# A change to a kernel

A Trainium2 kernel in Tile. Each change is traced through the code before it is run; then its result is given, and at the end why.

## The inputs

From the reference program:

~~~python
D_MODEL = 1024
BATCH = 1
SEQ = 256
DEPTH = 2
N_MEM = 256
D_FF = 2816
EPS = 1e-6
GLA_HEADS = 4
GLA_DK = D_MODEL // 2 // GLA_HEADS
GLA_DV = D_MODEL // GLA_HEADS
GLA_GATE_RANK = 16
GLA_GATE_TAU = 16.0
GLA_CHUNK = 64
MLA_HEADS = 8
MLA_Q_RANK = 384
MLA_KV_RANK = 256
MLA_NOPE = 128
MLA_ROPE = 64
MLA_DV = 128
ROPE_BASE = 10000.0
Q_BLOCK = 128
MEM_HEADS = 4
MEM_DH = 128
MEM_Q_WIDTH = MEM_HEADS * MEM_DH
MIX_WIDTH = D_MODEL + MEM_Q_WIDTH
GLA_WIDTHS = (GLA_HEADS * GLA_DK, GLA_HEADS * GLA_DK, GLA_HEADS * GLA_DV,
              GLA_GATE_RANK, GLA_HEADS * GLA_DV, MEM_Q_WIDTH)
GLA_IN = sum(GLA_WIDTHS)
GLA_SPLITS = tuple(int(c) for c in np.cumsum(GLA_WIDTHS)[:-1])
MLA_WIDTHS = (MLA_Q_RANK, MLA_KV_RANK, MLA_ROPE, MEM_Q_WIDTH)
MLA_IN = sum(MLA_WIDTHS)
MLA_SPLITS = tuple(int(c) for c in np.cumsum(MLA_WIDTHS)[:-1])
N_GLA = (DEPTH + 1) // 2
N_MLA = DEPTH // 2
RET_HEADS = 4
RET_QK_DIM = 128
RET_V_DIM = 256
MLSTM_HEADS = 4
MLSTM_QK_DIM = 128
def setup_inputs(seed=0):
    out = dict(first_inputs(seed))
    for name, value in second_inputs(seed + 1).items():
        if name != "x":
            out[name + "_2"] = value
    return out
def setup_inputs(seed=0):
    import zlib
    import numpy as np
    out = dict(_drawn_inputs(seed))
    spreads = {}
    factors = {'ffn1_norm': 3.849,
     'ffn2_norm': 5.106,
     'mix_norm': 2.693,
     'mem_norm': 8.0,
     'memq_norm': 8.0,
     'memk_norm': 8.0,
     'gla_b_alpha': 2.801,
     'gla_out_norm': 5.767,
     'mla_q_norm': 8.0,
     'mla_kv_norm': 8.0,
     'mla_qn_norm': 8.0,
     'mla_qr_norm': 8.0,
     'mla_kn_norm': 8.0,
     'mla_kr_norm': 8.0,
     'b_merge_2': 8.0,
     'conv_b_2': 8.0,
     'ret_norm_g_2': 26.29,
     'mlstm_norm_g_2': 190.991}
    for name, (base, spread) in spreads.items():
        noise = np.random.default_rng([zlib.crc32(name.encode()), seed]).standard_normal(out[name].shape)
        drawn = base * np.exp(spread * noise) if base else spread * noise
        out[name] = __import__('jax').numpy.asarray(drawn.astype(out[name].dtype))
    for name, factor in factors.items():
        out[name] = (out[name] * factor).astype(out[name].dtype)
    return out
~~~

## The kernel

This version passes the check below. Parts that the changes do not touch are left out, as marked.

~~~python
import math
from collections import deque
from contextlib import ExitStack
import numpy as np
import concourse.bass as bass
import concourse.tile as tile
from concourse import mybir
F32 = mybir.dt.float32
F32R = mybir.dt.float32r
I32 = mybir.dt.int32
AF = mybir.ActivationFunctionType
ALU = mybir.AluOpType
AX = mybir.AxisListType
PSUM = bass.MemoryType.PSUM
P = 128
T = 256
D = 1024
KD = D // P
# ... lines 19 to 23 left out
def pack(w, nk, fw):
    k, f = w.shape
    kt = k // P
    a = w.reshape(kt // nk, nk, P, f // fw, fw).transpose(3, 0, 2, 1, 4)
    return np.ascontiguousarray(a).reshape(-1, P, nk * fw)
# ... lines 29 to 53 left out
    same = (r[:, None] // 64) == (r[None, :] // 64)
# ... lines 55 to 80 left out
def arrays_of(a):
# ... lines 82 to 84 left out
    vec = []
# ... lines 86 to 88 left out
        vec.append(m.astype(np.float32, copy=False))
    for i in range(2):
        for n in ("ffn1_norm", "ffn2_norm", "mix_norm", "mem_norm", "memq_norm", "memk_norm"):
            put(f"{n}{i}", cols(a[n][i]))
        for b, s in ((1, "ffn1"), (2, "ffn2")):
            d[f"gu{b}_{i}"] = swiglu_chunks(a[f"{s}_w_gate"][i], a[f"{s}_w_up"][i], 0)
            d[f"dn{b}_{i}"] = pack(a[f"{s}_w_down"][i], 11, P)
        wkv = a["mem_w_kv"][i]
        d[f"mk_{i}"] = pack(wkv[:, :512], KD, 256)
        d[f"mv_{i}"] = pack(wkv[:, 512:], 4, 512)
# ... lines 99 to 106 stand in the diff
    d["g_v"] = pack(w[:, 1024:2048], 4, 512)
    d["g_r"] = pack(w[:, 2064:3088], KD, 256)
    d["qm_0"] = pack(w[:, 3088:3600], KD, 256)
    sel = np.zeros((48, NH, P), np.float32)
# ... lines 111 to 157 left out
    d["vec"] = np.ascontiguousarray(np.concatenate(vec, axis=1))
    d.update({"c_" + k: v for k, v in constants().items()})
    return d, off
def plan():
    o = []
# ... lines 163 to 171 stand in the diff
    return o
def build(tc, I, out, off, upto=None, dbg=None):
    nc = tc.nc
    ctx = ExitStack()
    with ctx:
        cst = ctx.enter_context(tc.tile_pool(name="cst", bufs=1))
        rawp = ctx.enter_context(tc.tile_pool(name="rawp", bufs=3))
        hlp = ctx.enter_context(tc.tile_pool(name="hlp", bufs=3))
        ap = ctx.enter_context(tc.tile_pool(name="ap", bufs=1))
        pp = ctx.enter_context(tc.tile_pool(name="pp", bufs=4, space=PSUM))
        ctx.enter_context(tc.manual_schedule())
        uid = [0]
# ... lines 184 to 190 stand in the diff
            return tl([P, T], "k1", dt, name)
        def k2(name="t", dt=F32):
            return tl([P, 2, T], "k2", dt, name)
        def k4(name="t", dt=F32):
            return tl([P, 4, T], "k4", dt, name)
        def small(n, name="s"):
            return tl([P, n], "sm" if n <= 8 else "sx", F32, name)
        def acc(name="acc"):
            return pp.tile([P, 512], F32, tag="acc", name=nm(name))
        def ps(name="ps"):
            return pp.tile([P, 512], F32, tag="ps", name=nm(name))
        mm = nc.tensor.matmul
        def act(o, i, func=AF.Copy, scale=1.0, bias=0.0, accum=None):
            if accum is None:
                nc.scalar.activation(o, i, func, scale=scale, bias=bias)
            else:
                nc.scalar.activation(o, i, func, scale=scale, bias=bias, accum_out=accum)
        def tt(o, a, b, op):
            nc.vector.tensor_tensor(out=o, in0=a, in1=b, op=op)
        def mul(o, a, b):
            tt(o, a, b, ALU.mult)
        def add(o, a, b):
            tt(o, a, b, ALU.add)
        def sub(o, a, b):
            tt(o, a, b, ALU.subtract)
        def stt(o, a, s, b, op0, op1):
            nc.vector.scalar_tensor_tensor(out=o, in0=a, scalar=s, in1=b, op0=op0, op1=op1)
        def ts(o, a, s1, op0, s2=None, op1=None):
            if s2 is None:
                nc.vector.tensor_scalar(out=o, in0=a, scalar1=s1, scalar2=None, op0=op0)
            else:
                nc.vector.tensor_scalar(out=o, in0=a, scalar1=s1, scalar2=s2, op0=op0, op1=op1)
# ... lines 223 to 237 left out
        S = stream
        def load_to(i):
            while S.loaded <= min(i, len(order) - 1):
                name, c = order[S.loaded]
                src = I[name][c]
                n = src.shape[1]
                t = rawp.tile([P, 2048], F32, tag="raw", name=nm("raw"))
                if S.loaded > 4 and late:
                    nc.sync.dma_start(*late.popleft())
                if S.loaded == 0:
                    for q in range(4):
                        nc.sync.dma_start(t[:, q * n // 4:(q + 1) * n // 4], src[:, q * n // 4:(q + 1) * n // 4])
                else:
                    nc.sync.dma_start(t[:, :n], src)
                S.raw[S.loaded] = (t, n)
                S.loaded += 1
        def pieces(j):
            load_to(j)
            t, n = S.raw.pop(j)
            hi = hlp.tile([P, 2048], F32R, tag="hi", name=nm("hi"))
            lo = hlp.tile([P, 2048], F32R, tag="lo", name=nm("lo"))
            S.hl[j] = (hi, lo)
            def piece(a, b):
                act(hi[:, a:b], t[:, a:b])
                sub(lo[:, a:b], t[:, a:b], hi[:, a:b].bitcast(F32))
            return [(a, min(n, a + 512), piece) for a in range(0, n, 512)]
        def pump(n=1):
            while n and S.todo:
                a, b, f = S.todo.popleft()
                f(a, b)
                n -= 1
        def get(name):
            i = S.pos
            assert order[i][0] == name, (order[i], name)
            pump(99)
            while S.prepped <= min(i + PREP, len(order) - 1):
                S.todo.extend(pieces(S.prepped))
                if S.prepped < i + PREP:
                    pump(99)
                S.prepped += 1
            load_to(i + PREP + LOAD)
            S.pos += 1
            S.units = 0
            return S.hl.pop(i)
        def unit(n=1):
            S.units += n
            if S.units % 4 < n:
                pump()
            S.all += n
            if S.all % 8 < n:
                tick()
# ... lines 289 to 296 stand in the diff
            except StopIteration:
                if e in side:
                    side.remove(e)
                return False
            return True
        def tick():
            for e in list(side):
                e[2] += e[1]
                while e[2] >= 1.0:
# ... lines 306 to 311 stand in the diff
                    step(e)
        def wave(lists, skew=1):
            n = max(len(x) for x in lists)
            for s in range(n + skew * (len(lists) - 1)):
                for h, x in enumerate(lists):
                    j = s - skew * h
                    if 0 <= j < len(x):
                        x[j]()
                        yield
        def three(o, wh, wl, xh, xl, start, stop):
            mm(o, wh, xh, start=start, stop=False, skip_group_check=True)
            mm(o, wl, xh, start=False, stop=False, skip_group_check=True)
            mm(o, wh, xl, start=False, stop=stop, skip_group_check=True)
        def dense(name, kt, rhs, evac, nk, fw, per=2):
# ... lines 326 to 328 left out
            while left(name):
                if nk == kt:
                    hi, lo = get(name)
                    for fb in range(0, nf, per):
                        o = acc()
                        for f in range(fb, min(nf, fb + per)):
                            for k in range(kt):
                                c = k * fw + f * P
                                xh, xl = rhs(k)
# ... lines 338 to 343 left out
                else:
                    os = [acc() for _ in range((nf + 1) // 2)]
                    for kc in range(kt // nk):
                        hi, lo = get(name)
                        last = kc == kt // nk - 1
                        if last:
                            steps = [(b, f, j) for b in range(len(os)) for f in range(2 * b, min(nf, 2 * b + 2)) for j in range(nk)]
                        else:
                            steps = [(f // 2, f, j) for j in range(nk) for f in range(nf)]
                        for n, (b, f, j) in enumerate(steps):
# ... lines 354 to 356 left out
                            xh, xl = rhs(k)
# ... lines 358 to 363 left out
        def dense_tok(name, kt, lhs, evac, nk, fw):
# ... lines 365 to 367 left out
            while left(name):
                os = {(f, tb): acc() for f in range(nf) for tb in range(2)}
                for kc in range(kt // nk):
                    hi, lo = get(name)
                    for (f, tb), o in os.items():
                        s = slice(tb * P, tb * P + P)
                        for j in range(nk):
                            k = kc * nk + j
                            w = slice(j * fw + f * 512, j * fw + f * 512 + 512)
                            xh, xl = lhs(k)
# ... lines 378 to 384 left out
        def split(src, scale=None, w=T, name="x"):
            hi, lo = k1(name + "h", F32R), k1(name + "l", F32R)
            if scale is None:
                act(hi, src)
                sub(lo, src, hi.bitcast(F32))
            else:
                act(hi, src, scale=scale)
# ... lines 392 to 402 stand in the diff
        for n in CONST_NAMES:
            C[n] = cst.tile(list(I["c_" + n].shape), I32 if n == "gmask" else F32, name="c_" + n)
        sel = cst.tile([48, NH, P], F32, name="sel")
        late = deque([(C[n], I["c_" + n]) for n in CONST_NAMES] + [(sel, I["sel_alpha"])])
        ones = cst.tile([P, P], F32, name="ones")
        nc.gpsimd.memset(ones, 1.0)
        onesD = cst.tile([P, P], F32, name="onesD")
# ... lines 410 to 412 left out
        eps6 = cst.tile([P, 1], F32, name="eps6")
# ... lines 414 to 425 left out
        def rsq(o, sq, n, eps, tmp=None):
            act(o, sq, AF.Ln, scale=1.0 / n, bias=eps)
            act(o, o, AF.Exp, scale=-0.5)
            if tmp is not None:
                v, a = tmp
                ts(v, sq, 1.0 / n, ALU.mult, 1e-5 if eps is eps5 else 1e-6, ALU.add)
                act(a, o, AF.Square)
                mul(v, v, a)
                ts(v, v, -0.5, ALU.mult, 1.5, ALU.add)
                mul(o, o, v)
# ... lines 436 to 461 stand in the diff
        def v2(o, n=2):
            return o[:, :n * T].rearrange("p (n t) -> p n t", n=n)
        def hidden_pair(a, f, n, g, u, r):
            s = k2("silu")[:, :n]
            if r is not None:
# ... lines 467 to 472 left out
            hi, lo = a[f // 4]
# ... lines 474 to 480 left out
        def ffn1(which, i, xhl, rms, done):
            a = hidden_tiles()
            st = {}
            def evac(f, n, o):
                if "r" not in st:
                    st["r"] = rms.r()
                    st["r05"] = k1("r05")
                    ts(st["r05"], st["r"], 0.5, ALU.mult)
                j = f // 2
                if j % 2 == 0:
                    st["g"] = o
                else:
# ... lines 493 to 498 stand in the diff
                add(xs[f], xs[f], t)
                done(f)
            dense(f"dn{which}_{i}", KF, rhs4(a), down, 11, P)
# ... lines 502 to 510 stand in the diff
            return upto == name
        def next_plain():
            xhl = [None] * KD
            def done(f):
                xhl[f] = split(xs[f])
            return xhl, None, done
        class Mem:
# ... lines 518 to 538 stand in the diff
                act(Mem.r, r)
                Mem.rc = cst.tile([P, 2], F32, name="mem_rc")
                act(Mem.rc, rms.col())
            yield
        def mem_keys(i):
            Mem.k = k4("memk")
            def evac(f, n, o):
                mul(Mem.k[:, f:f + n], v2(o, n), bc(Mem.r, n))
            dense(f"mk_{i}", KD, lambda k: Mem.hl[k], evac, KD, 256)
        def mem_key_norm(i):
            g = small(1)
            mul(g, col(f"memq_norm{i}"), col(f"memk_norm{i}"))
            for a in range(0, 4, 2):
                x = Mem.k[:, a:a + 2]
                q = k2("hsq")
# ... lines 554 to 560 stand in the diff
                yield
        def mem_values(i):
            Mem.v = [k2("memv") for _ in range(2)]
            def evac(f, tb, o):
                act(flat(Mem.v[tb]), o, scale=Mem.rc[:, tb:tb + 1])
            dense_tok(f"mv_{i}", KD, lambda k: Mem.hl[k], evac, 4, 512)
        def transposes(srcs):
            p = ps()
            for j, a in enumerate(srcs):
                nc.tensor.transpose(p[:, j * P:(j + 1) * P], a, C["ident"])
# ... lines 571 to 597 stand in the diff
                    stt(mx, mx, -1.0, r, ALU.mult, ALU.mult)
                    e = st["e"] = k2("e")
                    for tb in range(2):
                        act(e[:, tb], p[:, tb], AF.Exp, scale=r[:, tb:tb + 1], bias=mx[:, tb:tb + 1], accum=sm_[:, tb:tb + 1])
                    nc.vector.reciprocal(sm_, sm_)
                    for tb in range(2):
                        ts(e[:, tb], e[:, tb], sm_[:, tb:tb + 1], ALU.mult)
                def flip():
                    e = st.pop("e")
                    p = transposes([e[:, tb, mb * P:(mb + 1) * P] for mb in range(2) for tb in range(2)])
                    w = st["w"] = k2("pt")
# ... lines 609 to 620 stand in the diff
            for a in range(2):
                p = ps()
                for j in range(2):
                    h = 2 * a + j
                    mm(p[:, j * T:(j + 1) * T], sel[32:48, h], al[32:48, :], start=True, stop=True)
# ... lines 626 to 659 left out
        def gla_products(G):
            q, k = G.pop("q"), G.pop("k")
            for n, x in (("eq", q), ("ek", k), ("el", k), ("ei", q)):
                for a in range(2):
                    s = slice(2 * a, 2 * a + 2)
                    mul(G[n][:, s], G[n][:, s], x[:, s])
                    yield
# ... lines 667 to 683 left out
        def gla_head(h, G, v, gate, put):
# ... lines 685 to 720 left out
            def norm():
                t = st.pop("o")
                mul(t, t, bc(st.pop("r"), 2))
                for j in range(2):
                    f = 2 * h + j
                    stt(t[:, j], t[:, j], col("g_norm", j), gate[f // 4][:, f % 4], ALU.mult, ALU.mult)
                    put(f, t[:, j])
# ... lines 728 to 757 stand in the diff
            def __getitem__(self, k):
                return self.f(k)
        def gla_layer(i, xhl, rms, done):
# ... lines 761 to 773 stand in the diff
                if f < 4:
# ... lines 775 to 796 stand in the diff
            dense_tok("g_v", KD, rhs, e_v, 4, 512)
            gate = [k4("gate") for _ in range(2)]
            def e_r(f, n, o):
                mul(gate[f // 4][:, f % 4:f % 4 + n], v2(o, n), bc(st["r"], n))
            mixhl = [None] * KD
# ... lines 802 to 814 stand in the diff
            rhs = lambda k: xhl[k]
            ckv, cq = [None] * 2, [None] * 3
            kvhl, qhl = [None] * 2, [None] * 3
            krope = [k1("krope") for _ in range(2)]
            kvr, qr = Rms(), Rms()
            def latent(x, rm, g, outs):
                r = rm.r(len(x) * P)
                yield
                for j, t in enumerate(x):
                    stt(t, t, col(g, j), r, ALU.mult, ALU.mult)
                    outs[j] = split(t)
                yield
            def rope(x, w, n, out):
                act(w[0:64], x[64:128])
                act(w[64:128], x[0:64])
                mul(x, x, bc(C["rcos"], n))
                mul(w, w, bc(C["rsin"], n))
                add(out, x, w)
            def key_rope(x):
                q = k1("sq")
# ... lines 835 to 841 stand in the diff
                x3 = x.unsqueeze(1)
                rope(x3, k1("sw").unsqueeze(1), 1, x3)
                yield
                for j in range(2):
                    ts(krope[j], x, C["parity"][:, j:j + 1], ALU.mult)
                yield
            def e_c(f, n, o):
                if f == 0:
                    st["r"] = rms.r()
                for j in range(n):
                    t = k1("c")
                    mul(t, o[:, j * T:(j + 1) * T], st["r"])
                    if f + j < 2:
                        ckv[f + j] = t
# ... lines 856 to 873 stand in the diff
                q = k2("hsq")
                act(q, v2(o), AF.Square)
                act(t, v2(o))
# ... lines 877 to 890 stand in the diff
            def e_uq(f, n, o):
                q = k2("qsq")
                act(q, v2(o), AF.Square)
                if f < 8:
                    act(qn[f // 4][:, f % 4:f % 4 + 2], v2(o), scale=col("m_qnn"))
# ... lines 896 to 898 left out
                def gen():
                    for j in range(2):
                        for tb in range(2):
# ... lines 902 to 905 left out
                            else:
                                c = 16 + 2 * (f - 8 + j) + 8 * tb
                                mm(pc[:, c:c + 2], a, C["parity"], start=True, stop=True)
                    if f >= 8:
                        rope(x, w, 2, qro[:, f - 8:f - 6])
# ... lines 911 to 920 stand in the diff
            mixhl = [None] * KD
            scale = 192 ** -0.5
            def head(h):
                hs = {}
# ... lines 925 to 931 stand in the diff
                    mm(p2[:, P:3 * P], qx[:, P:], kx, start=True, stop=True)
                    e = hs["e"] = flat(k2("e"))
                    for j in range(2):
                        c = 2 * h + j
                        stt(e[:, b[j]], p[:, b[j]], rq[:, c:c + 1], C["cmask"][:, b[j]], ALU.mult, ALU.add)
# ... lines 937 to 944 stand in the diff
                    ts(mx, mx, -scale, ALU.mult)
                    for j in range(2):
                        act(e[:, b[j]], e[:, b[j]], AF.Exp, scale=scale, bias=mx[:, j:j + 1], accum=sm_[:, j:j + 1])
                    nc.vector.reciprocal(sm_, sm_)
                    for j in range(2):
                        ts(e[:, b[j]], e[:, b[j]], sm_[:, j:j + 1], ALU.mult)
                def flip():
                    e = hs.pop("e")
                    p = transposes([e[:, j * P:(j + 1) * P] for j in range(3)])
                    w = hs["w"] = flat(k2("pt"))
# ... lines 955 to 976 stand in the diff
                m = small(2)
                t = v[tb][:, 2 * f:2 * f + 2]
                for j in range(2):
                    act(t[:, j], o[:, j * T:(j + 1) * T], accum=m[:, j:j + 1])
                ts(m, m, -1.0 / T, ALU.mult)
# ... lines 982 to 1003 left out
        def retention_head(h, q, k, v, gate, g, put):
            st = {}
            def scores():
# ... lines 1007 to 1045 left out
        def mlstm_head(h, G, q, k, v, gate, g, put):
# ... lines 1047 to 1059 left out
            def scores():
# ... lines 1061 to 1083 left out
        class Ln:
# ... lines 1085 to 1088 left out
            def add(self, f, y):
                x = xs[f]
                stt(x, x, ALPHA, y, ALU.mult, ALU.add)
                if f == 0:
                    self.s1, self.s2 = k1("s1"), k1("s2")
                    act(self.s2, x, AF.Square)
                    ts(self.s1, x, 1.0, ALU.mult)
# ... lines 1096 to 1123 stand in the diff
                    if last:
                        act(xs[f], n[f], AF.Identity, scale=g, bias=b)
                        nc.sync.dma_start(out[:, f, :], xs[f])
                    else:
                        hi, lo = k1("xh", F32R), k1("xl", F32R)
# ... lines 1129 to 1134 left out
        def mix_layer(i, xhl, ln):
# ... lines 1136 to 1150 left out
            rv, rg, mqk, mv, mo, ga, gb = ([None, None] for _ in range(7))
# ... lines 1152 to 1157 left out
            drain()
            oret = [(k4("oh", F32R), k4("ol", F32R)) for _ in range(2)]
            def put_ret(h, o):
                hi, lo = oret[h // 2]
# ... lines 1162 to 1164 left out
            heads = [retention_head(h, rot[0][:, h], rot[1][:, h], rv, rg, f"s_ret_norm_g{i}", put_ret) for h in range(4)]
            fill(wave([h[:3] for h in heads]), 1.7)
            pair(rg, "rg")
            def e_raw(dst, b=None):
                def evac(f, n, o):
# ... lines 1170 to 1172 left out
                    else:
                        for j in range(n):
                            act(d[:, j], o[:, j * T:(j + 1) * T], AF.Identity, bias=col(f"s_bm{i}", b + f + j))
                return evac
            dense(f"s_rg{i}", KD, rhs, e_raw(rg), KD, 256)
            drain()
# ... lines 1179 to 1193 stand in the diff
                z = k1("z")
                act(z, o[:, :T], AF.Identity, bias=col(f"s_bif{i}"))
# ... lines 1196 to 1215 stand in the diff
            pair(ga, "ga")
            dense(f"s_ga{i}", KD, rhs, e_raw(ga, 0), KD, 256)
            pair(gb, "gb")
            drain()
# ... lines 1220 to 1239 left out
        def ffn2(i, xhl, ln):
# ... lines 1241 to 1248 left out
            def evac(f, n, o):
                j = f // 2
                if j % 2 == 0:
                    st["g"] = o
                else:
                    hidden_pair(a, 4 + (j // 2) * 2, 2, v2(st["g"]), v2(o), None)
            dense(f"s_gub{i}", KD, rhs, evac, KD, 256)
# ... lines 1256 to 1265 stand in the diff
            return
        xhl, rms, _ = nxt
        nxt = next_rms("ffn2_norm0")
        gla_layer(0, xhl, rms, nxt[2])
        if stop("mix_0"):
            return
        xhl, rms, _ = nxt
# ... lines 1273 to 1276 left out
        xhl, rms, _ = nxt
# ... lines 1278 to 1281 left out
        xhl, rms, _ = nxt
# ... lines 1283 to 1286 left out
        xhl, rms, _ = nxt
# ... lines 1288 to 1291 left out
        xhl = nxt[0]
        for i in range(2):
# ... lines 1294 to 1299 left out
            xhl = ln2.hl
            if i == 0 and stop("s_0"):
                return
def kernel(**inputs):
# ... lines 1304 to 1307 left out
    I = {n: nc.dram_tensor(n, a.shape, mybir.dt.from_np(a.dtype), kind="ExternalInput").ap() for n, a in arrays.items()}
# ... lines 1309 to 1314 left out
~~~

## The check

Each version is built for the chip and then run in the instruction-level simulator with its race detector on. The run must end, and the outputs must be finite and agree with the reference within bounds. A version can fail by a data race, a semaphore race, a deadlock, NaN or inf, wrong values, a read of memory that it has not written, or a refusal by the build. The simulator fills memory that was never written with NaN and refuses most reads of bytes that still belong to an earlier tile. Tile gives a tile its slot at its first write; tiles of one tag take their slots in the order in which the code first writes them, while other ready work may be reordered; a deadlock over slots is found when the kernel is built.

## Change 1, to the kernel above

~~~diff
--- before.py
+++ after.py
@@ -99,8 +99,8 @@
         wo = a["w_out"][i]
         if i == 0:
             wo = np.concatenate([wo[D:], wo[:D]])
-        d[f"woa_{i}"] = pack(wo[:D], 2, D)
-        d[f"wob_{i}"] = pack(wo[D:], 4, 512)
+        d[f"woa_{i}"] = pack(wo[:512], 2, D)
+        d[f"wob_{i}"] = pack(wo[512:], KD, 256)
     w = a["gla_w_in"][0]
     d["g_a"] = pack(zero_pad(np.concatenate([np.zeros((D, 32), w.dtype), w[:, 2048:2064]], axis=1), P), KD, P)
     d["g_qk"] = pack(w[:, :1024], KD, 256)
@@ -163,9 +163,9 @@
     for i in range(2):
         o += [f"gu1_{i}", f"dn1_{i}"]
         if i == 0:
-            o += ["g_a", "g_qk", "mk_0", "mv_0", "qm_0", "g_v", "g_r"]
+            o += ["mk_0", "g_a", "g_qk", "qm_0", "mv_0", "g_v", "g_r"]
         else:
-            o += ["m_c", "qm_1", "m_uk", "m_uq", "m_uv", "mk_1", "mv_1"]
+            o += ["mk_1", "m_c", "m_uk", "m_uv", "m_uq", "qm_1", "mv_1"]
         o += [f"woa_{i}", f"wob_{i}", f"gu2_{i}", f"dn2_{i}"]
     for i in range(2):
         o += [f"s_{n}{i}" for n in ("rqk", "rv", "rg", "mqk", "if", "mv", "mo", "ga", "gb", "pr", "pm", "wo", "gua", "gub", "dn")]
@@ -184,7 +184,7 @@
         def nm(s):
             uid[0] += 1
             return f"{s}_{uid[0]}"
-        BUFS = {"k1": 52, "k2": 8, "k4": 11, "sm": 24, "sx": 5}
+        BUFS = {"k1": 43, "k2": 8, "k4": 11, "sm": 24, "sx": 5}
         def tl(shape, tag, dt=F32, name="t"):
             return ap.tile(shape, dt, tag=tag, name=nm(name), bufs=BUFS[tag])
         def k1(name="t", dt=F32):
@@ -289,8 +289,10 @@
         def left(name):
             return S.pos < len(order) and order[S.pos][0] == name
         side = []
-        def fill(steps, rate):
-            side.append([iter(steps), rate, 0.0])
+        def fill(steps, rate, delay=0):
+            e = [iter(steps), rate, 1.0 - rate - delay * rate]
+            side.append(e)
+            return e
         def step(e):
             try:
                 next(e[0])
@@ -306,6 +308,9 @@
                     e[2] -= 1.0
                     if not step(e):
                         break
+        def finish(e):
+            while step(e):
+                pass
         def drain():
             while side:
                 for e in list(side):
@@ -392,11 +397,14 @@
                 stt(lo, src, scale, hi.bitcast(F32), ALU.mult, ALU.subtract)
             return hi, lo
         C = {}
-        xs = [k1("x") for _ in range(KD)]
+        xt = cst.tile([P, KD, T], F32, name="x")
+        xs = [xt[:, f] for f in range(KD)]
         vec = cst.tile([P, I["vec"].shape[1]], F32, name="vec")
-        nc.scalar.dma_start(vec, I["vec"])
-        for f in range(KD):
-            nc.scalar.dma_start(xs[f], I["x"][:, f, :])
+        nc.scalar.dma_start(vec[:, :KD], I["vec"][:, :KD])
+        for f in range(0, KD, 2):
+            nc.scalar.dma_start(xt[:, f:f + 2], I["x"][:, f:f + 2])
+        load_to(1)
+        nc.scalar.dma_start(vec[:, KD:], I["vec"][:, KD:])
         def col(name, j=0):
             o, n = off[name]
             return vec[:, o + j:o + j + 1]
@@ -436,26 +444,29 @@
         class Rms:
             def __init__(self):
                 self.s = None
+            def square(self, x):
+                q = k1("sq")
+                act(q, x, AF.Square)
+                return q
+            def sum(self, q):
+                if self.s is None:
+                    self.s = q
+                else:
+                    add(self.s, self.s, q)
             def add(self, x):
-                if self.s is None:
-                    self.s = k1("s2")
-                    act(self.s, x, AF.Square)
-                else:
-                    q = k1("sq")
-                    act(q, x, AF.Square)
-                    add(self.s, self.s, q)
+                self.sum(self.square(x))
             def r(self, n=D, name="r"):
                 p = ps()
                 mm(p[:, :T], ones, self.s, start=True, stop=True)
                 r = k1(name)
-                rsq(r, p[:, :T], n, eps6)
+                rsq(r, p[:, :T], n, eps6, (k1(), k1()))
                 return r
             def col(self, n=D):
                 p = ps()
                 for tb in range(2):
                     mm(p[:, tb:tb + 1], self.s[:, tb * P:(tb + 1) * P], ones[:, 0:1], start=True, stop=True)
                 r = small(2)
-                rsq(r, p[:, 0:2], n, eps6)
+                rsq(r, p[:, 0:2], n, eps6, (small(2), small(2)))
                 return r
         def bc(t, n):
             return t.unsqueeze(1).to_broadcast([P, n, t.shape[1]])
@@ -493,6 +504,8 @@
                     hidden_pair(a, (j // 2) * 2, 2, v2(st["g"]), v2(o), st["r"])
             dense(f"gu{which}_{i}", KD, lambda k: xhl[k], evac, KD, 256)
             exp_tables()
+            if which == 1:
+                fill(mem_parts(i), 0.6)
             def down(f, n, o):
                 t = k1("t")
                 mul(t, o[:, :T], st["r05"])
@@ -502,9 +515,20 @@
         def next_rms(gname):
             rms = Rms()
             xhl = [None] * KD
+            wait = []
             def done(f):
-                xhl[f] = split(xs[f], col(gname, f))
-                rms.add(xs[f])
+                x, g = xs[f], col(gname, f)
+                hi, lo = xhl[f] = k1("xh", F32R), k1("xl", F32R)
+                act(hi, x, scale=g)
+                q = rms.square(x)
+                def rest():
+                    stt(lo, x, g, hi.bitcast(F32), ALU.mult, ALU.subtract)
+                    rms.sum(q)
+                wait.append(rest)
+                if len(wait) > 1 or f == KD - 1:
+                    wait.pop(0)()
+                if f == KD - 1 and wait:
+                    wait.pop(0)()
             return xhl, rms, done
         def stop(name):
             dump("x_" + name, xs)
@@ -518,21 +542,23 @@
             r = rc = None
         def flat(t):
             return t.rearrange("p n t -> p (n t)")
-        def mem_load():
-            Mem.x = [k4("mem") for _ in range(2)]
-            for j in range(2):
-                nc.sync.dma_start(Mem.x[j], I["mem"][:, 4 * j:4 * j + 4, :])
         def mem_parts(i):
-            rms = None
-            if Mem.r is None:
-                rms = Rms()
+            rms = Rms() if Mem.r is None else None
             Mem.hl = [None] * KD
-            for f in range(KD):
-                x = Mem.x[f // 4][:, f % 4]
-                if rms:
-                    rms.add(x)
-                Mem.hl[f] = split(x, col(f"mem_norm{i}", f))
-                yield
+            x = []
+            def load(j):
+                if j < 4:
+                    x.append(k2("mem"))
+                    nc.sync.dma_start(x[j], I["mem"][:, 2 * j:2 * j + 2])
+            load(0)
+            yield
+            for j in range(4):
+                load(j + 1)
+                for f in (2 * j, 2 * j + 1):
+                    Mem.hl[f] = split(x[j][:, f % 2], col(f"mem_norm{i}", f))
+                    if rms:
+                        rms.add(x[j][:, f % 2])
+                    yield
             if rms:
                 r = rms.r()
                 Mem.r = cst.tile([P, T], F32, name="mem_r")
@@ -554,7 +580,6 @@
                 act(q, x, AF.Square)
                 p = ps()
                 mm(p, ones, flat(q), start=True, stop=True)
-                yield
                 r = k2("hr")
                 rsq(r, v2(p), P, eps6, (k2(), q))
                 stt(x, x, g, r, ALU.mult, ALU.mult)
@@ -571,27 +596,26 @@
             return p
         def mem_attention(q, outhl):
             scale = P ** -0.5
-            p = ps()
+            rq = small(8)
             for a in range(2):
+                p = ps()
                 s = k2("qsq")
                 act(s, q[:, 2 * a:2 * a + 2], AF.Square)
                 for j in range(2):
                     for tb in range(2):
-                        c = 2 * (2 * a + j) + tb
+                        c = 2 * j + tb
                         mm(p[:, c:c + 1], s[:, j, tb * P:(tb + 1) * P], ones[:, 0:1], start=True, stop=True)
+                r = rq[:, 4 * a:4 * a + 4]
+                rsq(r, p[:, :4], P, eps6, (small(4), small(4)))
+                ts(r, r, scale, ALU.mult)
                 yield
-            rq = small(8)
-            rsq(rq, p[:, :8], P, eps6, (small(8), small(8)))
-            ts(rq, rq, scale, ALU.mult)
-            yield
             def head(h):
                 st = {}
                 def scores():
-                    p = st["s"] = ps()
+                    p = ps()
                     for tb in range(2):
                         mm(p[:, tb * T:(tb + 1) * T], q[:, h, tb * P:(tb + 1) * P], Mem.k[:, h], start=True, stop=True)
-                def soft():
-                    p = v2(st.pop("s"))
+                    p = v2(p)
                     r = rq[:, 2 * h:2 * h + 2]
                     mx, sm_ = small(2), small(2)
                     nc.vector.tensor_reduce(out=mx, in_=p, axis=AX.X, op=ALU.max)
@@ -609,12 +633,11 @@
                     act(flat(w), p)
                 def value():
                     w = st.pop("w")
-                    p = st["o"] = ps()
+                    p = ps()
                     for mb in range(2):
                         mm(p[:, :T], flat(Mem.v[mb])[:, h * P:(h + 1) * P], w[:, mb], start=mb == 0, stop=mb == 1)
-                def parts():
-                    outhl[h] = split(st.pop("o")[:, :T])
-                return [scores, soft, flip, value, parts]
+                    outhl[h] = split(p[:, :T])
+                return [scores, flip, value]
             yield from wave([head(h) for h in range(4)])
         def gla_gates(al, G):
             lg = G["lg"] = k4("lg")
@@ -728,30 +751,28 @@
             return [update, out, stat, norm]
         def w_out(i, mixhl, done):
             os = [acc() for _ in range(4)]
-            for kc in range(4):
+            for kc in range(2):
                 hi, lo = get(f"woa_{i}")
                 for j in range(2):
-                    for b, o in enumerate(os):
-                        for f in (2 * b, 2 * b + 1):
-                            k = 2 * kc + j
-                            c = j * D + f * P
-                            three(o[:, (f % 2) * T:(f % 2 + 1) * T], hi[:, c:c + P], lo[:, c:c + P],
-                                  *mixhl[k], k == 0 and f % 2 == 0, False)
+                    for f in range(KD):
+                        k = 2 * kc + j
+                        c = j * D + f * P
+                        three(os[f // 2][:, (f % 2) * T:(f % 2 + 1) * T], hi[:, c:c + P], lo[:, c:c + P],
+                              *mixhl[k], k == 0 and f % 2 == 0, False)
+                        unit()
+            drain()
+            for b, o in enumerate(os):
+                hi, lo = get(f"wob_{i}")
+                for f in range(2):
+                    for j in range(KD):
+                        c = j * 256 + f * P
+                        three(o[:, f * T:(f + 1) * T], hi[:, c:c + P], lo[:, c:c + P], *mixhl[4 + j], False, j == KD - 1)
+                        if f == 0 or j < KD - 1:
                             unit()
-            drain()
-            for fb in range(2):
-                hi, lo = get(f"wob_{i}")
-                for b in (2 * fb, 2 * fb + 1):
-                    o = os[b]
-                    for f in (2 * b, 2 * b + 1):
-                        for j in range(4):
-                            c = j * 512 + (f - 4 * fb) * P
-                            three(o[:, (f % 2) * T:(f % 2 + 1) * T], hi[:, c:c + P], lo[:, c:c + P],
-                                  *mixhl[8 + j], False, j == 3)
-                            unit()
-                    for f in (2 * b, 2 * b + 1):
-                        add(xs[f], xs[f], o[:, (f % 2) * T:(f % 2 + 1) * T])
-                        done(f)
+                for f in range(2):
+                    add(xs[2 * b + f], xs[2 * b + f], o[:, f * T:(f + 1) * T])
+                    done(2 * b + f)
+                unit()
         class Late:
             def __init__(self, f):
                 self.f = f
@@ -761,13 +782,14 @@
             G = {}
             st = {}
             rhs = lambda k: xhl[k]
-            mem_load()
+            mem_keys(i)
             def e_a(f, n, o):
                 st["r"] = rms.r()
                 st["rc"] = rms.col()
                 al = k1("al")
                 mul(al, o[:, :T], st["r"])
-                fill(gla_gates(al, G), 1.2)
+                fill(gla_gates(al, G), 1.4, 2)
+            fill(mem_key_norm(i), 0.5)
             dense("g_a", KD, rhs, e_a, KD, P)
             G["q"], G["k"] = k4("q"), k4("k")
             def e_qk(f, n, o):
@@ -775,22 +797,19 @@
                     stt(G["q"][:, f:f + n], v2(o, n), P ** -0.5, bc(st["r"], n), ALU.mult, ALU.mult)
                 else:
                     mul(G["k"][:, f - 4:f - 4 + n], v2(o, n), bc(st["r"], n))
-            fill(mem_parts(i), 1.2)
             dense("g_qk", KD, rhs, e_qk, KD, 256)
-            drain()
-            fill(gla_products(G), 2)
-            mem_keys(i)
-            drain()
-            fill(gla_scores(G), 1)
-            fill(mem_key_norm(i), 1)
-            mem_values(i)
             drain()
             qm = k4("qm")
             def e_qm(f, n, o):
                 mul(qm[:, f:f + n], v2(o, n), bc(st["r"], n))
+            fill(gla_products(G), 2)
             dense("qm_0", KD, rhs, e_qm, KD, 256)
+            drain()
+            fill(gla_scores(G), 1)
+            mem_values(i)
+            drain()
             outm = [None] * 4
-            fill(mem_attention(qm, outm), 2)
+            fill(mem_attention(qm, outm), 1.8)
             v = [k4("v") for _ in range(2)]
             def e_v(f, tb, o):
                 act(flat(v[tb][:, 2 * f:2 * f + 2]), o, scale=st["rc"][:, tb:tb + 1])
@@ -802,13 +821,13 @@
             def put(f, o):
                 mixhl[f] = split(o)
             heads = [gla_head(h, G, v, gate, put) for h in range(4)]
-            fill(wave([h[:3] for h in heads]), 1.4)
+            fill(wave([h[:3] for h in heads]), 1.5, 1)
             dense("g_r", KD, rhs, e_r, KD, 256)
             drain()
             for g in gate:
                 act(g, g, AF.Silu)
             exp_tables()
-            fill(wave([h[3:] for h in heads]), 1)
+            fill(wave([h[3:] for h in heads]), 1.3)
             w_out(i, Late(lambda k: mixhl[k - 4] if k >= 4 else outm[k]), done)
         def mla_layer(i, xhl, rms, done):
             st = {}
@@ -835,7 +854,6 @@
                 act(q, x, AF.Square)
                 p = ps()
                 mm(p[:, :T], C["block64"], q, start=True, stop=True)
-                yield
                 r = k1("r")
                 rsq(r, p[:, :T], 64, eps6, (k1(), k1()))
                 stt(x, x, col("m_krn"), r, ALU.mult, ALU.mult)
@@ -856,18 +874,15 @@
                         kvr.add(t)
                     elif f + j == 2:
                         fill(latent(ckv, kvr, "m_kvn", kvhl), 1)
-                        fill(key_rope(t), 0.5)
+                        fill(key_rope(t), 0.5, 1)
                     else:
                         cq[f + j - 3] = t
                         qr.add(t)
                 if f == 4:
-                    fill(latent(cq, qr, "m_qn", qhl), 1)
+                    fill(latent(cq, qr, "m_qn", qhl), 1, 1)
+            mem_keys(i)
+            fill(mem_key_norm(i), 0.5)
             dense("m_c", KD, rhs, e_c, KD, 256)
-            qm = k4("qm")
-            def e_qm(f, n, o):
-                mul(qm[:, f:f + n], v2(o, n), bc(st["r"], n))
-            dense("qm_1", KD, rhs, e_qm, KD, 256)
-            drain()
             kn = [k4("kn") for _ in range(2)]
             def e_uk(f, c, o):
                 t = kn[f // 4][:, f % 4:f % 4 + 2]
@@ -877,14 +892,16 @@
                 def gen():
                     p = ps()
                     mm(p, ones, flat(q), start=True, stop=True)
-                    yield
                     r = k2("hr")
                     rsq(r, v2(p), P, eps6, (k2(), q))
                     stt(t, t, col("m_knn"), r, ALU.mult, ALU.mult)
                     yield
                 fill(gen(), 1)
             dense("m_uk", 2, lambda k: kvhl[k], e_uk, 2, 1024)
-            mem_load()
+            v = [k4("v") for _ in range(2)]
+            def e_v(f, tb, o):
+                act(flat(v[tb][:, 2 * f:2 * f + 2]), o)
+            dense_tok("m_uv", 2, lambda k: kvhl[k], e_v, 2, 1024)
             qn, qro = [k4("qn") for _ in range(2)], k4("qro")
             pc = ps("qcol")
             rq = small(32)
@@ -911,10 +928,6 @@
                     yield
                 fill(gen(), 1)
             dense("m_uq", 3, lambda k: qhl[k], e_uq, 3, 512)
-            v = [k4("v") for _ in range(2)]
-            def e_v(f, tb, o):
-                act(flat(v[tb][:, 2 * f:2 * f + 2]), o)
-            dense_tok("m_uv", 2, lambda k: kvhl[k], e_v, 2, 1024)
             drain()
             rsq(rq[:, :16], pc[:, :16], P, eps6, (small(16), small(16)))
             rsq(rq[:, 16:], pc[:, 16:32], 64, eps6, (small(16), small(16)))
@@ -925,7 +938,7 @@
                 q, k, qx, kx = qn[h // 4][:, h % 4], kn[h // 4][:, h % 4], qro[:, h // 2], krope[h % 2]
                 b = (slice(0, P), slice(P, 3 * P))
                 def scores():
-                    p, p2 = hs["s"], hs["s2"] = ps(), ps()
+                    p, p2 = ps(), ps()
                     mm(p[:, :P], q[:, :P], k[:, :P], start=True, stop=True)
                     mm(p[:, P:3 * P], q[:, P:], k, start=True, stop=True)
                     mm(p2[:, :P], qx[:, :P], kx[:, :P], start=True, stop=True)
@@ -937,8 +950,6 @@
                     for j in range(2):
                         c = 16 + h + 8 * j
                         stt(e[:, b[j]], p2[:, b[j]], rq[:, c:c + 1], e[:, b[j]], ALU.mult, ALU.add)
-                def soft():
-                    e = hs["e"]
                     mx, sm_ = small(2), small(2)
                     for j in range(2):
                         nc.vector.tensor_reduce(out=mx[:, j:j + 1], in_=e[:, b[j]], axis=AX.X, op=ALU.max)
@@ -955,22 +966,22 @@
                     act(w[:, :3 * P], p[:, :3 * P])
                 def value():
                     w = hs.pop("w")
-                    p = hs["o"] = ps()
+                    p = ps()
                     hh = slice((h % 2) * P, (h % 2) * P + P)
                     mm(p[:, :T], v[0][:, h // 2, hh], w[:, :T], start=True, stop=False)
                     mm(p[:, P:T], v[1][:, h // 2, hh], w[:, T:3 * P], start=False, stop=True)
-                def parts():
-                    mixhl[h] = split(hs.pop("o")[:, :T])
-                return [scores, soft, flip, value, parts]
-            fill(wave([head(h) for h in range(8)]), 5)
-            for _ in mem_parts(i):
-                pass
-            mem_keys(i)
-            fill(mem_key_norm(i), 1)
+                    mixhl[h] = split(p[:, :T])
+                return [scores, flip, value]
+            qm = k4("qm")
+            def e_qm(f, n, o):
+                mul(qm[:, f:f + n], v2(o, n), bc(st["r"], n))
+            fill(wave([head(h) for h in range(8)]), 3)
+            e = fill(mem_parts(i), 2.5)
+            dense("qm_1", KD, rhs, e_qm, KD, 256)
+            finish(e)
+            outm = [None] * 4
+            fill(mem_attention(qm, outm), 1.2)
             mem_values(i)
-            drain()
-            outm = [None] * 4
-            fill(mem_attention(qm, outm), 3)
             w_out(i, Late(lambda k: mixhl[k] if k < 8 else outm[k - 8]), done)
         def centered(v):
             def evac(f, tb, o):
@@ -1096,28 +1107,28 @@
                     return
                 q = k1("sq")
                 if f == KD - 1:
-                    p = self.p = ps()
-                    mm(p[:, :T], onesD, self.s1, start=True, stop=False, skip_group_check=True)
-                    mm(p[:, T:], onesD, self.s2, start=False, stop=False, skip_group_check=True)
+                    p, p2 = self.p = ps(), ps()
+                    mm(p[:, :T], onesD, self.s1, start=True, stop=False)
+                    mm(p2[:, :T], onesD, self.s2, start=True, stop=False)
                     act(q, x, AF.Square)
-                    mm(p[:, :T], onesD, x, start=False, stop=True, skip_group_check=True)
-                    mm(p[:, T:], onesD, q, start=False, stop=True, skip_group_check=True)
+                    mm(p[:, :T], onesD, x, start=False, stop=True)
+                    mm(p2[:, :T], onesD, q, start=False, stop=True)
                 else:
                     act(q, x, AF.Square)
                     add(self.s1, self.s1, x)
                     add(self.s2, self.s2, q)
             def finish(self, last=False):
-                p = self.p
+                p, p2 = self.p
                 mean = p[:, :T]
                 m2, v = k1("m2"), k1("var")
                 act(m2, mean, AF.Square)
-                tt(v, p[:, T:], m2, ALU.max)
+                n = [k1("n") for _ in range(KD)]
+                for f in range(2):
+                    sub(n[f], xs[f], mean)
+                tt(v, p2[:, :T], m2, ALU.max)
                 sub(v, v, m2)
                 act(v, v, AF.Ln, bias=eps5)
                 act(v, v, AF.Exp, scale=-0.5)
-                n = [k1("n") for _ in range(KD)]
-                for f in range(2):
-                    sub(n[f], xs[f], mean)
                 for f in range(KD):
                     g, b = col(self.g, f), col(self.b, f)
                     mul(n[f], n[f], v)
@@ -1179,15 +1190,16 @@
             for t in rg:
                 act(t, t, AF.Silu)
             exp_tables()
-            fill(wave([h[3:] for h in heads]), 0.5)
+            ret = fill(wave([h[3:] for h in heads]), 0.25, 10)
             pair(mqk, "mqk")
             def e_conv(f, n, o):
+                x = [o[:, j * T:(j + 1) * T] for j in range(n)]
+                t = [mqk[(f + j) // 4][:, (f + j) % 4] for j in range(n)]
                 for j in range(n):
-                    x = o[:, j * T:(j + 1) * T]
-                    t = mqk[(f + j) // 4][:, (f + j) % 4]
-                    act(t, x, AF.Identity, scale=col(f"s_cw{i}3", f + j), bias=col(f"s_conv_b{i}", f + j))
-                    for d in range(1, 4):
-                        stt(t[:, d:], x[:, :T - d], col(f"s_cw{i}{3 - d}", f + j), t[:, d:], ALU.mult, ALU.add)
+                    act(t[j], x[j], AF.Identity, scale=col(f"s_cw{i}3", f + j), bias=col(f"s_conv_b{i}", f + j))
+                for d in range(1, 4):
+                    for j in range(n):
+                        stt(t[j][:, d:], x[j][:, :T - d], col(f"s_cw{i}{3 - d}", f + j), t[j][:, d:], ALU.mult, ALU.add)
             dense(f"s_mqk{i}", KD, rhs, e_conv, KD, 256)
             G = {}
             def e_if(f, n, o):
@@ -1196,20 +1208,20 @@
                 for t in mqk:
                     act(t, t, AF.Silu)
                 exp_tables()
-                fill(mlstm_gates(z, G), 0.5)
+                G["e"] = fill(mlstm_gates(z, G), 0.5, 1)
             dense(f"s_if{i}", KD, rhs, e_if, KD, P)
             pair(mv, "mv")
             dense_tok(f"s_mv{i}", KD, rhs, centered(mv), 4, 512)
-            drain()
+            finish(G["e"])
             oml = [None] * KD
             def put_ml(h, o):
                 for j in range(2):
                     oml[2 * h + j] = split(o[:, j])
             heads = [mlstm_head(h, G, mqk[0][:, h], mqk[1][:, h], mv, mo, f"s_mlstm_norm_g{i}", put_ml) for h in range(4)]
-            fill(wave([h[:4] for h in heads]), 2.2)
+            core = fill(wave([h[:4] for h in heads]), 2.2)
             pair(mo, "mo")
             dense(f"s_mo{i}", KD, rhs, e_raw(mo), KD, 256)
-            drain()
+            finish(core)
             for t in mo:
                 act(t, t, AF.Sigmoid)
             fill(wave([h[4:] for h in heads]), 0.5)
@@ -1256,10 +1268,19 @@
             exp_tables()
             dense(f"s_dn{i}", KF, rhs4(a), lambda f, n, o: ln.add(f, o[:, :T]), 11, P)
         xhl, rms, done = next_rms("ffn1_norm0")
+        first = pieces(0)
         for f in range(KD):
             xhl[f] = split(xs[f], col("ffn1_norm0", f))
+            if f % 2:
+                a, b, piece = first.pop(0)
+                piece(a, b)
+        S.prepped = 1
+        S.todo.extend(pieces(1))
         for f in range(KD):
             rms.add(xs[f])
+            if f % 2:
+                pump()
+        S.prepped = 2
         nxt = next_rms("mix_norm0")
         ffn1(1, 0, xhl, rms, nxt[2])
         if stop("ffn1_0"):
~~~

### Trace

1. Hunks in order.
- Packing: `woa` is 512 rows in 2 chunks, `wob` 1024 rows in 4 chunks of width 2048.
- `plan()`: new weight order.
- `BUFS["k1"]`: 52 to 43.
- `fill` gains a delay and returns its entry; `finish` is new.
- `xs` becomes views of a `cst` tile; `vec` loads in two pieces; `load_to(1)` is early.
- `Rms` is split, with a Newton step.
- `ffn1` fills `mem_parts`; `next_rms` defers `rest`.
- `Mem.x` moves from tag k4 to k2.
- Memory attention has fewer stages; `w_out` is reordered; the gla and mla layers are reordered.
- `Ln` sums take two banks.
- In `mix_layer` one drain becomes `finish(G["e"])`, another `finish(core)`.
- The startup splits pieces 0 and 1.

2. Packing against `w_out`. `pack(wo[:512], 2, D)` gives kt=4, so 2 chunks of 2×1024; `for kc in range(2)` takes 2, with `c = j * D + f * P`. `pack(wo[512:], KD, 256)` gives 1024/256 = 4 chunks; the loop over four `os` takes 4, with `c = j * 256 + f * P`. `mixhl[4 + j]` covers k=4..11. All agree.

3. Do the start flags in `w_out` lose a partial sum? Per bank, k=0 with f even has start=True, which clears the bank's bits; the f odd half then finds clear bits and overwrites, as the Trainium skill's PSUM page describes. Every later matmul has start False. The adds follow both halves' last matmul, so sums are kept.

4. Plan order. Layer 0 calls mk_0, g_a, g_qk, qm_0, mv_0, g_v, g_r; layer 1 calls mk_1, m_c, m_uk, m_uv, m_uq, qm_1, mv_1. Both match `plan()`, so the assert in `get` holds.

5. Early load and startup. `load_to(1)` runs before `late` is bound, but `S.loaded > 4` is false for loads 0 and 1, so `late` is not evaluated. `pieces(0)` has 2048/512 = 4 pieces; f=1,3,5,7 pop four. Piece set 1 is pumped four times, then `S.prepped = 2`. Two of three hi/lo slots are used. The first visible `put` is `ffn1_norm0`, the eight columns loaded first; tile tracking orders either portion anyway.

6. Is `Mem.hl` complete before `mem_keys`? `mem_parts` needs one load step, eight splits and a final step: 10. It starts at 1−0.6=0.4. `dn1` has 22×8=176 products, which at one unit each gives 22 ticks, 0.4+13.2=13 steps. `Mem.r` and `Mem.rc` therefore exist before `mem_keys`. Two `mem` tiles overlap at a time in k2.

7. Are `kvhl` and `qhl` filled, now that `qm_1` and its drain no longer stand between? `latent(ckv)` is filled at f=2 with start value 0. The last m_c chunk has 2×8=16 products, two ticks, and `latent` needs two steps: r, then both splits. `latent(cq)` starts at −1: m_uk's 16 products give two ticks, and m_uv's 8 products at one unit or more give another, which makes at least two steps. Both are ready. The unit lines inside `dense` are left out; one unit per product is assumed from `w_out`.

8. Does memory attention read `Mem.v` unwritten in layer 1? It starts at 1−1.2=−0.2. `mem_values` has 16 products, at one or two units 2 or 4 ticks, at most floor(4.6)=4 steps. Those are two statistics steps, scores of head 0 and flip of head 0. The first `value` is step 6, after the `Mem.v` evacuation.

9. Is `mixhl[0..3]` there for woa in layer 1? Heads start at −2 and rate 3; qm_1's four ticks give 10 steps, mv_1 at least 6 more. `value` of head h is step 3h+4, head 3 at 13. It is there; `drain()` covers the rest before wob.

10. Do 43 k1 slots suffice? Eight fewer follow from `xs`, leaving one real slot less.
- ffn1 down, end: next `xhl` 16, `Mem.hl` 16, one sum, two deferred squares, r05 and t: 37.
- qm_1, last tick: `xhl` 16, `Mem.hl` 14 (8 steps, one a load), three heads' pairs 6, `krope` 2, r 1: 39.
- mv_1: `Mem.hl` 16, `mixhl` at most 16, `krope` 2: 34.
- w_out, last bank: `mixhl` part 16, next `xhl` 12, sum and squares 3: 31.
In gla the old code also held `xhl` and `Mem.hl` together beside gates and scores, within 44 slots. The gate and score bodies are left out. No printed count exceeds 43.

11. `next_rms` order. f=0 only queues; f=1..6 queue and pop one; f=7 pops two. Every `lo` and every square is consumed. The closures bind per call, so none sees another f.

12. k4 in `mix_layer`, the riskiest change: the removed drain leaves retention norms alive during `s_mo`. `ret` starts at 1−0.25−2.5=−1.75: steps fall on ticks 11, 15, 19, 23, if `h[3:]` is one stage. mqk gives 8 ticks, if 1, mv 4 or 8. With 4, mo spans ticks 14 to 21: at worst `oret` 4, rg[1] 1, mqk 2, mv 2, mo 2 = 11, against 11 slots. With 8, rg[1] dies at tick 23 and the count is no larger. The head bodies are left out, so extra k4 or k2 holders cannot be counted. `oret` readers come after `drain()`, and `finish(core)` precedes the Sigmoid and the last stages.

13. k2 in the attention waves. With three stages and skew 1, a wave holds two of e and pt at a time. Layer 1 overlaps `Mem.v` 2, MLA 2, memory 2: 6 of 8. Retention outputs beside the mlstm core rest on left-out bodies; by the schedule of step 12 they shrink to one or none while the core's grow.

14. PSUM. `Ln.add` holds two `ps` banks until the means are read, of four; each bank has one group, so no start clears the other. `mem_attention` writes four finished columns per bank at `c = 2 * j + tb`, and `rq[:, 4a:4a+4]` restores index 2h+tb. `pc` holds one bank through m_uq as before. The added Newton step has one PSUM input per VectorE instruction.

15. Space: nine k1 tiles of 1 KiB go, 8 KiB of `xt` arrive, so the total falls.

16. Weighing: no printed line fails. The riskiest new access is the late `oret`/`rg` holding, which the count of 11 closes on the printed lines; a slot deadlock through unseen head bodies is the remaining risk. The forecast is a pass.

Verdict before the run: it passes the check (chance of passing: 73 in 100).

### Result

The version deadlocked.

~~~text
DeadlockException: Deadlock detected!
Tile raw_1138_9742 (needed by I-9743, InstDMACopy from kernel.py::251) is waiting for a slot of tag 'raw' of pool 'rawp' (bufs=3); all of that tag's slots are held by raw_1108_9519, raw_1115_9577, raw_1122_9645.
If the tiles on a line above must be live at the same time, raise bufs= for their tag or give some of them another tag.
  line 1331, in kernel: with tile.TileContext(nc) as tc:
~~~

## Trying a fix

The message says that the load I-9743 of raw_1138_9742 waits while raw_1108_9519, raw_1115_9577 and raw_1122_9645 hold all 3 slots of `raw`. The name gaps 7, 7 and 16 place it likely at the first `get` of `qm_1`, with prefetch so deep that raw_1108 is still being cut during that chunk. Its pieces are emitted by `pump()`. The change runs `fill(mem_parts(i), 2.5)` there: the entry starts at -1.5, its first tick queues the mem load on `nc.sync` behind I-9743, and its second emits two splits. ScalarE then waits on that mem load ahead of a remaining piece of raw_1108, likely the fourth. The circle is closed: load, piece, split, mem load, load. A repair can take the mem loads out of the weight queue; doing so in `load(j)` covers both uses of `mem_parts`, whatever the ticks.

~~~diff
--- before.py
+++ after.py
@@ -550,5 +550,5 @@
                 if j < 4:
                     x.append(k2("mem"))
-                    nc.sync.dma_start(x[j], I["mem"][:, 2 * j:2 * j + 2])
+                    nc.scalar.dma_start(x[j], I["mem"][:, 2 * j:2 * j + 2])
             load(0)
             yield
~~~

The mem loads now stand in the ScalarE queue in code order, so in that queue no weight load precedes the load that a split waits for; weight loads then wait only for their own pieces. No tile is added. The new risk is ScalarE waiting for a `k2` slot, but two mem tiles beside the heads' `e` and `pt` stay within 8. Later slot faults in unprinted head bodies, or a `k1` count above 43, could have been hidden. Chance of passing: 76 in 100.

The patched version passed the check.

The pass confirms that moving the memory loads off `nc.sync` removes the cycle; the patched version was not run on a chip. It does not confirm the place, the prefetch depth or the tick position, which rest on left-out lines. The patch cures the fault and gives up no reordering; ScalarE now issues these loads. The forecast's "their own pieces" is false: a weight load waits for the pieces of the tile that held its slot.

## Why change 1 failed

The rule joins code and skill. `load_to` may place a weight load ahead of the pieces that free its slot, which is harmless only while nothing that ScalarE needs before those pieces stands behind that load. `tc.manual_schedule()` makes each engine issue its instructions in the order written, so one that has to wait holds up everything written after it on its engine; the Trainium skill's PSUM page gives ScalarE a strict FIFO queue, and its DMA page has waits held on the issuing sequencer. The old `mem_load()` came well before its splits, and a later `get` with `pump(99)` emitted the pieces in between.

On a chip. The build stops while the instructions are being ordered, so no program exists and nothing reaches a chip.

The trace in hindsight. Step 6 examined `mem_parts` but asked only whether its steps finish and how many `mem` tiles live in k2. It never asked which queue carries `nc.sync.dma_start(x[j], I["mem"][:, 2 * j:2 * j + 2])`. Step 10 counted eight steps in `qm_1` without placing the loads and splits among the `pump` calls, and no step tested tag `raw`.

The printed code gave the question: `rawp` has `bufs=3`, `load_to` issues ahead of queued pieces, and rate 2.5 can put a load and its reader in one chunk. Rate 0.6 in `dn1` is gentler: the first load and its split are two ticks apart, more than one 11-product chunk, so a `get` with `pump(99)` normally falls between them.

Step 16's "no printed line fails" is false: the printed mem load on `nc.sync` does. That step placed the remaining slot risk in unseen head bodies; the message names `raw` instead. The k1, k2 and k4 counts do not bear on this cycle. The patched version passed with those counts as they stood, so the runs showed no second fault.

To carry over. When a load moves into a generator interleaved with a prefetching weight stream on the same DMA queue, place its first reader against the conversions that free the prefetch slots: a reader emitted before them on their engine can close a cycle through that queue.
